# Arena layout and ordering where one layer's expert results are gathered and the next layer's norm begins

A Trainium2 kernel in raw Bass, reviewed for correctness before it was run.

## The reference

~~~python
import math
import numpy as np
import jax
import jax.numpy as jnp
from jax import lax
D_MODEL = 1024
BATCH = 1
SEQ = 256
DEPTH = 2
CTX_LEN = 256
GRID_W = 64
ROPE_BASE = 10000.0
EPS = 1e-6
DA_HEADS = 4
DA_DIM = 64
DA_VDIM = 2 * DA_DIM
Q_BLOCK = 128
SW_HEADS = 8
SW_KV_HEADS = 2
SW_GROUP = SW_HEADS // SW_KV_HEADS
SW_DIM = 64
WINDOW = 128
RT_HEADS = 4
RT_KDIM = 64
RT_VDIM = 128
RT_CHUNK = 128
BRANCH_W = 512
N_BRANCH = 3
SPLIT_SIZES = (
    DA_HEADS * 2 * DA_DIM, DA_HEADS * 2 * DA_DIM, DA_HEADS * DA_VDIM,
    SW_HEADS * SW_DIM, SW_KV_HEADS * SW_DIM, SW_KV_HEADS * SW_DIM,
    RT_HEADS * RT_KDIM, RT_HEADS * RT_KDIM, RT_HEADS * RT_VDIM,
    RT_HEADS * RT_VDIM,
    N_BRANCH * D_MODEL,
)
D_IN = sum(SPLIT_SIZES)
N_EXPERTS = 16
N_GROUPS = 4
EXPERTS_PER_GROUP = N_EXPERTS // N_GROUPS
TOP_K = 2
D_EXPERT = 512
kernel_name = "hybrid_diffusion_trunk_diffattn_swa_retnet_groupmoe"
def rms_norm(x, g):
    xf = x.astype(jnp.float32)
    y = xf * lax.rsqrt(jnp.mean(xf * xf, axis=-1, keepdims=True) + EPS)
    return (y * g.astype(jnp.float32)).astype(x.dtype)
def group_norm_heads(o, g):
    of = o.astype(jnp.float32)
    mu = jnp.mean(of, axis=-1, keepdims=True)
    var = jnp.mean(jnp.square(of - mu), axis=-1, keepdims=True)
    y = ((of - mu) * lax.rsqrt(var + EPS)).reshape(o.shape[0], o.shape[1], -1)
    return (y * g.astype(jnp.float32)).astype(o.dtype)
def adaln(cond, w, b):
    m = jax.nn.silu(cond) @ w + b
    return jnp.split(m[..., None, :], 6, axis=-1)
def modulate(h, shift, scale):
    return h * (1 + scale) + shift
def axial_rope(n_tokens, dim):
    n_rows = n_tokens // GRID_W
    quarter = dim // 4
    inv = ROPE_BASE ** (-jnp.arange(quarter, dtype=jnp.float32) / quarter)
    rows = jnp.repeat(jnp.arange(n_rows, dtype=jnp.float32), GRID_W)
    cols = jnp.tile(jnp.arange(GRID_W, dtype=jnp.float32), n_rows)
    ang = jnp.concatenate([rows[:, None] * inv, cols[:, None] * inv], axis=-1)
    return jnp.cos(ang), jnp.sin(ang)
def apply_rope(x, cos, sin):
    half = x.shape[-1] // 2
    shape = (cos.shape[0],) + (1,) * (x.ndim - 3) + (half,)
    cos, sin = cos.reshape(shape), sin.reshape(shape)
    x1, x2 = x[..., :half], x[..., half:]
    return jnp.concatenate([x1 * cos - x2 * sin, x2 * cos + x1 * sin], axis=-1).astype(x.dtype)
def split_heads(p):
    b, n = p.shape[:2]
    idx = np.cumsum(SPLIT_SIZES)[:-1].tolist()
    aq, ak, av, bq, bk, bv, cq, ck, cv, cg, gates = jnp.split(p, idx, axis=-1)
    return (aq.reshape(b, n, DA_HEADS, 2, DA_DIM), ak.reshape(b, n, DA_HEADS, 2, DA_DIM),
            av.reshape(b, n, DA_HEADS, DA_VDIM),
            bq.reshape(b, n, SW_HEADS, SW_DIM), bk.reshape(b, n, SW_KV_HEADS, SW_DIM),
            bv.reshape(b, n, SW_KV_HEADS, SW_DIM),
            cq.reshape(b, n, RT_HEADS, RT_KDIM), ck.reshape(b, n, RT_HEADS, RT_KDIM),
            cv.reshape(b, n, RT_HEADS, RT_VDIM), cg, gates)
def diff_softmax(q, k, v, lam):
    s = jnp.einsum('bqhmd,bkhmd->bhmqk', q, k).astype(jnp.float32) * (DA_DIM ** -0.5)
    p = jax.nn.softmax(s, axis=-1)
    a = p[:, :, 0] - lam * p[:, :, 1]
    return jnp.einsum('bhqk,bkhe->bqhe', a.astype(v.dtype), v)
def diff_attention_latent(q, k, v, kc, vc, lam):
    b, n = q.shape[:2]
    k_all = jnp.concatenate([kc, k], axis=1)
    v_all = jnp.concatenate([vc, v], axis=1)
    qb = jnp.moveaxis(q.reshape(b, n // Q_BLOCK, Q_BLOCK, DA_HEADS, 2, DA_DIM), 1, 0)
    o = lax.map(lambda blk: diff_softmax(blk, k_all, v_all, lam), qb)
    return jnp.moveaxis(o, 0, 1).reshape(b, n, DA_HEADS, DA_VDIM)
def diff_out(o, g, lam_init):
    o = rms_norm(o, g) * (1 - lam_init)
    return o.reshape(o.shape[0], o.shape[1], -1)
def window_attention_latent(q, k, v, kc, vc, sink):
    b, n = q.shape[:2]
    nb = n // WINDOW
    scale = SW_DIM ** -0.5
    qb = q.reshape(b, nb, WINDOW, SW_KV_HEADS, SW_GROUP, SW_DIM)
    pad = ((0, 0), (WINDOW, WINDOW), (0, 0), (0, 0))
    kp = jnp.pad(k, pad).reshape(b, nb + 2, WINDOW, SW_KV_HEADS, SW_DIM)
    vp = jnp.pad(v, pad).reshape(b, nb + 2, WINDOW, SW_KV_HEADS, SW_DIM)
    kb = jnp.concatenate([kp[:, :-2], kp[:, 1:-1], kp[:, 2:]], axis=2)
    vb = jnp.concatenate([vp[:, :-2], vp[:, 1:-1], vp[:, 2:]], axis=2)
    s_win = jnp.einsum('bnqkgd,bnskd->bnkgqs', qb, kb).astype(jnp.float32) * scale
    qpos = jnp.arange(WINDOW)[:, None]
    spos = jnp.arange(3 * WINDOW)[None, :]
    abs_k = jnp.arange(nb)[:, None, None] * WINDOW - WINDOW + spos
    valid = (jnp.abs(spos - WINDOW - qpos) <= WINDOW)[None] & (abs_k >= 0) & (abs_k < n)
    s_win = jnp.where(valid[None, :, None, None], s_win, -jnp.inf)
    s_ctx = jnp.einsum('bnqkgd,bckd->bnkgqc', qb, kc).astype(jnp.float32) * scale
    s_sink = jnp.broadcast_to(sink.astype(jnp.float32).reshape(1, 1, SW_KV_HEADS, SW_GROUP, 1, 1),
                              s_win.shape[:-1] + (1,))
    p = jax.nn.softmax(jnp.concatenate([s_sink, s_ctx, s_win], axis=-1), axis=-1)
    n_ctx = kc.shape[1]
    p_ctx = p[..., 1:1 + n_ctx].astype(v.dtype)
    p_win = p[..., 1 + n_ctx:].astype(v.dtype)
    o = (jnp.einsum('bnkgqc,bckd->bnqkgd', p_ctx, vc)
         + jnp.einsum('bnkgqs,bnskd->bnqkgd', p_win, vb))
    return o.reshape(b, n, SW_HEADS * SW_DIM)
def window_attention_context(qc, kc, vc, sink):
    b, n = qc.shape[:2]
    qg = qc.reshape(b, n, SW_KV_HEADS, SW_GROUP, SW_DIM)
    s = jnp.einsum('bqkgd,bckd->bkgqc', qg, kc).astype(jnp.float32) * (SW_DIM ** -0.5)
    s_sink = jnp.broadcast_to(sink.astype(jnp.float32).reshape(1, SW_KV_HEADS, SW_GROUP, 1, 1),
                              s.shape[:-1] + (1,))
    p = jax.nn.softmax(jnp.concatenate([s_sink, s], axis=-1), axis=-1)[..., 1:]
    o = jnp.einsum('bkgqc,bckd->bqkgd', p.astype(vc.dtype), vc)
    return o.reshape(b, n, SW_HEADS * SW_DIM)
def retention_scan(q, k, v, log_gamma, state0):
    b, n = q.shape[:2]
    nc = n // RT_CHUNK
    lg = log_gamma.astype(jnp.float32)
    pos = jnp.arange(RT_CHUNK, dtype=jnp.float32)
    diff = pos[:, None] - pos[None, :]
    decay = jnp.where(diff >= 0, jnp.exp(jnp.maximum(diff, 0.0)[None] * lg[:, None, None]), 0.0)
    q_decay = jnp.exp((pos + 1)[:, None] * lg)[..., None]
    k_decay = jnp.exp((RT_CHUNK - 1 - pos)[:, None] * lg)[..., None]
    chunk_decay = jnp.exp(RT_CHUNK * lg)[:, None, None]
    def step(state, xs):
        qc, kc, vc = xs
        inner = jnp.einsum('bqhd,bkhd->bhqk', qc, kc) * decay
        o = (jnp.einsum('bhqk,bkhe->bqhe', inner, vc)
             + jnp.einsum('bqhd,bhde->bqhe', qc * q_decay, state))
        state = state * chunk_decay + jnp.einsum('bkhd,bkhe->bhde', kc * k_decay, vc)
        return state, o
    xs = tuple(jnp.swapaxes(t.astype(jnp.float32).reshape(b, nc, RT_CHUNK, RT_HEADS, -1), 0, 1)
               for t in (q, k * (RT_KDIM ** -0.5), v))
    state, o = lax.scan(step, state0, xs)
    return jnp.swapaxes(o, 0, 1).reshape(b, n, RT_HEADS, RT_VDIM).astype(v.dtype), state
def bi_retention(q, k, v, qc, kc, vc, log_gamma):
    zero = jnp.zeros((q.shape[0], RT_HEADS, RT_KDIM, RT_VDIM), jnp.float32)
    flip = lambda t: jnp.flip(t, axis=1)
    oc_f, st_f = retention_scan(qc, kc, vc, log_gamma[0], zero)
    oc_b, st_b = retention_scan(flip(qc), flip(kc), flip(vc), log_gamma[1], zero)
    ox_f, _ = retention_scan(q, k, v, log_gamma[0], st_f)
    ox_b, _ = retention_scan(flip(q), flip(k), flip(v), log_gamma[1], st_b)
    return ox_f + flip(ox_b), oc_f + flip(oc_b)
def retention_out(o, gate, gn_g):
    return group_norm_heads(o, gn_g) * jax.nn.silu(gate)
def merge_branches(oa, ob, oc, gate_logits, w_branch, w_out):
    ga, gb, gc = jnp.split(jax.nn.sigmoid(gate_logits), N_BRANCH, axis=-1)
    y = ga * (oa @ w_branch[0]) + gb * (ob @ w_branch[1]) + gc * (oc @ w_branch[2])
    return y @ w_out
def token_mixers(hx, hc, cos, sin, w_in, lam_vec, lam_init, subln_g, sink, ret_decay, ret_gn_g,
                 w_branch, w_out, ctx_out):
    aq, ak, av, bq, bk, bv, cq, ck, cv, cg, gates = split_heads(hx @ w_in)
    aqc, akc, avc, bqc, bkc, bvc, cqc, ckc, cvc, cgc, gates_c = split_heads(hc @ w_in)
    aq, ak, bq, bk = (apply_rope(t, cos, sin) for t in (aq, ak, bq, bk))
    lv = lam_vec.astype(jnp.float32)
    lam = jnp.exp(jnp.sum(lv[0] * lv[1])) - jnp.exp(jnp.sum(lv[2] * lv[3])) + lam_init
    log_gamma = jax.nn.log_sigmoid(ret_decay.astype(jnp.float32))
    ret_x, ret_c = bi_retention(cq, ck, cv, cqc, ckc, cvc, log_gamma)
    y_x = merge_branches(diff_out(diff_attention_latent(aq, ak, av, akc, avc, lam), subln_g, lam_init),
                         window_attention_latent(bq, bk, bv, bkc, bvc, sink),
                         retention_out(ret_x, cg, ret_gn_g), gates, w_branch, w_out)
    if not ctx_out:
        return y_x, None
    y_c = merge_branches(diff_out(diff_softmax(aqc, akc, avc, lam), subln_g, lam_init),
                         window_attention_context(bqc, bkc, bvc, sink),
                         retention_out(ret_c, cgc, ret_gn_g), gates_c, w_branch, w_out)
    return y_x, y_c
def grouped_moe(h, router_w, router_b, w_gate, w_up, w_down):
    scores = jax.nn.sigmoid((h @ router_w).astype(jnp.float32))
    biased = scores + router_b.astype(jnp.float32)
    grouped = biased.reshape(biased.shape[:-1] + (N_GROUPS, EXPERTS_PER_GROUP))
    group_score = lax.top_k(grouped, TOP_K)[0].sum(-1)
    best = jnp.argmax(group_score, axis=-1)
    in_group = (best[..., None] == jnp.arange(N_GROUPS))[..., None]
    masked = jnp.where(in_group, grouped, -jnp.inf).reshape(biased.shape)
    _, idx = lax.top_k(masked, TOP_K)
    w = jnp.take_along_axis(scores, idx, axis=-1)
    w = w / jnp.sum(w, axis=-1, keepdims=True)
    combine = jnp.einsum('bnk,bnke->bne', w, jax.nn.one_hot(idx, N_EXPERTS, dtype=jnp.float32)).astype(h.dtype)
    out = jnp.zeros_like(h)
    for e in range(N_EXPERTS):
        he = jax.nn.silu(h @ w_gate[e]) * (h @ w_up[e])
        out = out + combine[..., e:e + 1] * (he @ w_down[e])
    return out
def setup_inputs(seed: int = 0) -> dict:
    key = jax.random.key(seed)
    ks = jax.random.split(key, 24)
    nrm = lambda k, shape, s: jax.random.normal(k, shape, jnp.float32) * s
    L, D, E, F = DEPTH, D_MODEL, N_EXPERTS, D_EXPERT
    gamma_logit = jnp.log(2.0 ** (5.0 + jnp.arange(RT_HEADS, dtype=jnp.float32)) - 1.0)
    return {
        "x": nrm(ks[0], (BATCH, SEQ, D), 1.0),
        "c": nrm(ks[1], (BATCH, D), 1.0),
        "ctx": nrm(ks[2], (BATCH, CTX_LEN, D), 1.0),
        "c_ctx": nrm(ks[3], (D,), 1.0),
        "w_ada": nrm(ks[4], (L, D, 6 * D), 0.5 * D ** -0.5),
        "b_ada": nrm(ks[5], (L, 6 * D), 0.01),
        "norm_mix_g": 1.0 + nrm(ks[6], (L, D), 0.05),
        "norm_ffn_g": 1.0 + nrm(ks[7], (L, D), 0.05),
        "w_in": nrm(ks[8], (L, D, D_IN), D ** -0.5),
        "diff_lambda": nrm(ks[9], (L, 4, DA_DIM), 0.1),
        "diff_subln_g": 1.0 + nrm(ks[10], (L, DA_VDIM), 0.05),
        "swa_sink": nrm(ks[11], (L, SW_HEADS), 0.5),
        "ret_decay": gamma_logit + nrm(ks[12], (L, 2, RT_HEADS), 0.1),
        "ret_gn_g": 1.0 + nrm(ks[13], (L, RT_HEADS * RT_VDIM), 0.05),
        "w_branch": nrm(ks[14], (L, N_BRANCH, BRANCH_W, D), BRANCH_W ** -0.5),
        "w_out": nrm(ks[15], (L, D, D), D ** -0.5),
        "router_w": nrm(ks[16], (D, E), D ** -0.5),
        "router_b": nrm(ks[17], (E,), 0.01),
        "w_exp_gate": nrm(ks[18], (L, E, D, F), D ** -0.5),
        "w_exp_up": nrm(ks[19], (L, E, D, F), D ** -0.5),
        "w_exp_down": nrm(ks[20], (L, E, F, D), F ** -0.5),
        "final_g": 1.0 + nrm(ks[21], (D,), 0.05),
    }
def reference(x, c, ctx, c_ctx, w_ada, b_ada, norm_mix_g, norm_ffn_g, w_in, diff_lambda, diff_subln_g,
              swa_sink, ret_decay, ret_gn_g, w_branch, w_out, router_w, router_b, w_exp_gate, w_exp_up,
              w_exp_down, final_g):
    cos, sin = axial_rope(x.shape[1], DA_DIM)
    for l in range(DEPTH):
        ctx_out = l < DEPTH - 1
        lam_init = 0.8 - 0.6 * math.exp(-0.3 * l)
        sh1, sc1, g1, sh2, sc2, g2 = adaln(c, w_ada[l], b_ada[l])
        csh1, csc1, cg1, csh2, csc2, cg2 = adaln(c_ctx, w_ada[l], b_ada[l])
        hx = modulate(rms_norm(x, norm_mix_g[l]), sh1, sc1)
        hc = modulate(rms_norm(ctx, norm_mix_g[l]), csh1, csc1)
        y_x, y_c = token_mixers(hx, hc, cos, sin, w_in[l], diff_lambda[l], lam_init, diff_subln_g[l],
                                swa_sink[l], ret_decay[l], ret_gn_g[l], w_branch[l], w_out[l], ctx_out)
        x = x + g1 * y_x
        hx2 = modulate(rms_norm(x, norm_ffn_g[l]), sh2, sc2)
        x = x + g2 * grouped_moe(hx2, router_w, router_b, w_exp_gate[l], w_exp_up[l], w_exp_down[l])
        if ctx_out:
            ctx = ctx + cg1 * y_c
            hc2 = modulate(rms_norm(ctx, norm_ffn_g[l]), csh2, csc2)
            ctx = ctx + cg2 * grouped_moe(hc2, router_w, router_b, w_exp_gate[l], w_exp_up[l], w_exp_down[l])
    return rms_norm(x, final_g)
_drawn_inputs = setup_inputs
def setup_inputs(seed=0):
    import zlib
    import numpy as np
    out = dict(_drawn_inputs(seed))
    spreads = {}
    factors = {'swa_sink': 8.0}
    for name, (base, spread) in spreads.items():
        noise = np.random.default_rng([zlib.crc32(name.encode()), seed]).standard_normal(out[name].shape)
        drawn = base * np.exp(spread * noise) if base else spread * noise
        out[name] = jnp.asarray(drawn.astype(out[name].dtype))
    for name, factor in factors.items():
        out[name] = (out[name] * factor).astype(out[name].dtype)
    return out
~~~

## The kernel before

This version failed with a data race:

~~~text
RaceCondition: Single-core race (core 0)
WRITE(arena) without proper synchronization with prior op READ(arena) that updates mods_out to 48, but this WRITE only waited on mods_out >= 32. Both are SDMA packets (numbered per (queue, engine) ring, over the whole run, in the order their producers registered them): prior is packets on HWDGE queue of Activation (qActDynamicHW) engines 0,1,2,3 (#26 on engine 0); current is packets on SWDGE queue 0 (qPoolDynamic) engines 0,1,2,3,4,5,6,7,8,9,10,11,12,13,14,15 (#48 on engine 0): different DMA queues, and nothing but a waited semaphore orders packets across queues. Remedy: wait the earlier DMA's [cut]
Prior Instruction I-4999 : ACT DMACopy wait:S[mods_row_ready]>=6 out=[dt.float32@mod_rows_set+8192:[[512, 4], [2048, 2], [1, 512]]] in=[dt.float32@arena_set+10240:[[802816, 4], [512, 2], [1, 512]]] queue=qActDynamicHW mode=Copy oob_is_err=True cce_op=AluOpType.bypass single_packet=False ant_dge_precooked=False  update:S[mods_out]+=16
Current Instruction I-7857 :  PL DMACopy out=[dt.float32@arena_set+10240:[[25088, 128], [1, 1024]]] in=[dt.float32@moe_results_set:[[1024, 2048], [1, 1024]], dt.int32@dest_i_set+7:[[8, 128], [1, 1]], R[Pool_last_index_7855]] queue=qPoolDynamic mode=Copy oob_is_err=True cce_op=AluOpType.bypass single_packet=False ant_dge_precooked=False  update:S[results_of_tile3_in]+=16
~~~

Parts that the change does not touch are left out, as marked.

~~~python
import math
from contextlib import ExitStack
import numpy as np
import concourse.bass as bass
from concourse import mybir
ALU = mybir.AluOpType
ACT = mybir.ActivationFunctionType
AX = mybir.AxisListType
F32 = mybir.dt.float32
BF16 = mybir.dt.bfloat16
I32 = mybir.dt.int32
P = 128
D = 1024
KD = D // P
SEQ = 256
CTX = 256
TOK = CTX + SEQ
NT = TOK // P
XT = CTX // P
DEPTH = 2
GRID_W = 64
EPS = 1e-6
HD = 64
SCALE = HD ** -0.5
DA_H, SW_H, SW_KV, RT_H = 4, 8, 2, 4
WINDOW = P
BW = 512
KB = BW // P
EXPERTS = 16
GROUPS = 4
FE = 512
KF = FE // P
COLS = 256
RING = 6
TILE = KD * COLS
CAP = 128
ROUNDS = TOK // CAP
NEG = -1e30
MODS = 6 * KD
AQ, AK, AV, BQ, BK, BV, CQ, CK, CV, CG, GATES = (int(v) for v in np.cumsum(
    [0, 512, 512, 512, 512, 128, 128, 256, 256, 512, 512]))
W_IN_TILES = GATES // COLS
ADA_GROUPS = 3
ADA_TILES = ADA_GROUPS * KD
ADA_W = MODS * P // ADA_GROUPS
DIRECT = 8
C_ID, C_COS, C_SIN, C_PERM, C_TRI, C_ONE, C_MUP, C_MLO, C_E, C_PRI, C_END = (int(v) for v in np.cumsum(
    [0, P, SEQ, SEQ, P, P, P, P, P, EXPERTS, EXPERTS]))
TAB = 384
# ... lines 50 to 95 left out
        add(("ada", 0, j))
    for l in range(DEPTH):
        ada = iter(range(DIRECT if l == 0 else 0, ADA_TILES))
        for j in range(W_IN_TILES):
            add(("in", l, j))
            if l == 0:
                for _ in range(ada_after(j) - ada_after(j - 1)):
                    add(("ada", 0, next(ada)))
        ada = iter(range(ADA_TILES))
        for b in BRANCH_ORDER:
            for quarter in range(4):
                add(("branch", l, 4 * b + quarter))
                add(("gate", l, 4 * b + quarter))
                if l + 1 < DEPTH:
                    add(("ada", l + 1, next(ada)))
                    add(("ada", l + 1, next(ada)))
        at += at % 2
        for j in range(D // COLS):
            add(("out", l, j))
        first = (at // 2) % 3
        expert_slots.append([(first + j) % 3 for j in range(3)])
        for j in range(3):
            for half in range(2):
                last[2 * expert_slots[l][j] + half] = ("expert", l, j)
        at = 2 * first
    return order, slots, expert_slots
UP_BANK, HID_BANK = (1, 7), (4, 0)
BRANCH_ORDER = (1, 2, 0)
class Steps:
    def __init__(self, engine, sem):
        self.engine, self.sem, self.n = engine, sem, 0
    def __call__(self, instruction):
        self.n += 1
        instruction.then_inc(self.sem, 1)
        self.engine.wait_ge(self.sem, self.n)
class Moe:
    def __init__(self, sem, name):
        self.gate = sem(name + "_gate_ready")
        self.up = sem(name + "_up_ready")
        self.rowsT = sem(name + "_rows_turned")
        self.hidT = sem(name + "_hidden_turned")
        self.down = sem(name + "_down_ready")
        self.silu = sem(name + "_silu_ready")
        self.rowsT_act = sem(name + "_rows_kept_act")
        self.rowsT_dve = sem(name + "_rows_kept_dve")
        self.hid = sem(name + "_hidden_ready")
        self.hidT_kept = sem(name + "_hidden_kept")
        self.y_act = sem(name + "_y_kept_act")
        self.y_dve = sem(name + "_y_kept_dve")
        self.idx = sem(name + "_tokens_in")
        self.rows = sem(name + "_rows_in")
        self.y = sem(name + "_y_out")
def trunk(nc, x, c, ctx, c_ctx, w_ada, b_ada, norm_mix_g, norm_ffn_g, w_in, diff_lambda, diff_subln_g,
          swa_sink, ret_decay, ret_gn_g, w_branch, w_out, router_w, router_b, w_exp_gate, w_exp_up,
          w_exp_down, final_g, consts, ret_consts, out):
    order, slots, expert_slots = weight_tiles()
    place = {key: n for n, key in enumerate(order)}
    ada_v = w_ada.rearrange("l (k p) (g c) -> l g k p c", p=P, g=ADA_GROUPS)
    in_v = w_in.rearrange("l (k p) c -> l p k c", p=P)
    branch_v = w_branch.rearrange("l b (k p) (h c) -> l b h p k c", p=P, c=COLS)
    out_v = w_out.rearrange("l (k p) (h c) -> l h p k c", p=P, c=COLS)
    gate_v = w_exp_gate.rearrange("l e (k p) c -> l e p k c", p=P)
    up_v = w_exp_up.rearrange("l e (k p) c -> l e p k c", p=P)
    down_v = w_exp_down.rearrange("l e (k p) c -> l e p k c", p=P)
    list_d = nc.dram_tensor("slot_tokens", (TOK * EXPERTS, 1), I32, kind="Internal").ap()
    h_d = nc.dram_tensor("moe_rows", (TOK, D), F32, kind="Internal").ap()
    y_d = nc.dram_tensor("moe_results", (TOK * EXPERTS, D), F32, kind="Internal").ap()
    mod_d = nc.dram_tensor("mod_rows", (DEPTH, 2, 2 * ADA_W), F32, kind="Internal").ap()
    list_v = list_d.rearrange("(q e) o -> e q o", e=EXPERTS)
    y_v = y_d.rearrange("(q e) d -> e q d", e=EXPERTS)
    with ExitStack() as stack:
        def sb(name, cols, dt=F32):
            return stack.enter_context(nc.sbuf_tensor(name, [P, cols], dt))
        def sem(name):
            return stack.enter_context(nc.semaphore(name))
        res = sb("residual", NT * D)[:, :].rearrange("p (t d) -> p t d", t=NT)
        hT = sb("hT", KD * TOK)[:, :].rearrange("p (k t) -> p k t", k=KD)
        ring = sb("ring", RING * TILE)
        cst = sb("cst", C_END)
        ret_tab = sb("ret_tab", RT_H * 2 * TAB)[:, :].rearrange("p (h j u) -> p h j u", h=RT_H, j=2)
        mods = sb("mods", DEPTH * 2 * 2 * KD)[:, :].rearrange("p (l c m) -> p l c m", l=DEPTH, c=2)
        gain = sb("gain", DEPTH * 512)[:, :].rearrange("p (l n) -> p l n", l=DEPTH)
        NCOL = DEPTH + DEPTH * KB
        p_col = sb("p_col", NCOL)
        cond = sb("cond", KD * 32)[:, :].rearrange("p (k c) -> p k c", c=32)
        sink = sb("sink", DEPTH * SW_H)
        rbias = sb("rbias", EXPERTS)
        loggam = sb("loggam", DEPTH * 2 * RT_H)
        lgwork = sb("lgwork", 4 * DEPTH * 2 * RT_H)[:, :].rearrange("p (a n) -> p a n", a=4)
        rw = sb("rw", KD * EXPERTS)[:, :].rearrange("p (k e) -> p k e", e=EXPERTS)
        lam = sb("lam", 10)
        eps = sb("eps", 1)
        ss = sb("ss", NT)
        rstd = sb("rstd", NT)
        st = sb("st", 2 * 16)[:, :].rearrange("p (b n) -> p b n", b=2)
        ssh = sb("ssh", NT * 4)[:, :].rearrange("p (t h) -> p t h", t=NT)
        rsh = sb("rsh", NT * 4)[:, :].rearrange("p (t h) -> p t h", t=NT)
        mnh = sb("mnh", NT * 4)[:, :].rearrange("p (t h) -> p t h", t=NT)
        ssc = sb("ssc", NT * 4)[:, :].rearrange("p (t h) -> p t h", t=NT)
        rsc = sb("rsc", NT * 4)[:, :].rearrange("p (t h) -> p t h", t=NT)
        def small(name, inner):
            return sb(name, NT * inner)[:, :].rearrange("p (t e) -> p t e", t=NT)
        score, biased, masked = small("score", EXPERTS), small("biased", EXPERTS), small("masked", EXPERTS)
        first, second = small("first", EXPERTS), small("second", EXPERTS)
        assign = sb("assign", NT * EXPERTS, BF16)[:, :].rearrange("p (t e) -> p t e", t=NT)
        tri_ones = sb("tri_ones", 2 * P, BF16)
        rt_a, rt_b, pairs = small("rt_a", EXPERTS), small("rt_b", EXPERTS), small("pairs", 6 * GROUPS)
        gsum, gsel, gtmp = small("gsum", GROUPS), small("gsel", GROUPS), small("gtmp", GROUPS)
        top, wsel, dest = small("top", 1), small("wsel", 2), small("dest", 2)
        dest_i = sb("dest_i", NT * 2, I32)
        tok_i = sb("tok_i", NT, I32)
        count_i = sb("count_i", 1, I32)
        idx_i = sb("idx_i", 1, I32)
        zero_i = sb("zero_i", TOK * EXPERTS // P, I32)
        ARENA = 25088
        arena = sb("arena", ARENA)
        def region(at, n):
            assert at + n <= ARENA
            return arena[:, at:at + n]
        def chunks(at, k, n=TOK):
            return region(at, k * n).rearrange("p (k t) -> p k t", k=k)
        aqT, akT, bqT, bkT = chunks(0, 4), chunks(2048, 4), chunks(6144, 4), chunks(8192, 2)
        av, bv = chunks(4096, NT, BW), chunks(9216, NT, P)
        cqT, ckT = chunks(9728, 2), chunks(10752, 2)
        cv, cg = chunks(11776, NT, BW), chunks(13824, NT, BW)
        prob = chunks(15872, 2, 1024)
        probT = region(17920, 1024)
        o_tok = [chunks(23040, NT, BW), chunks(18944, NT, BW), chunks(20992, NT, BW)]
        bk_raw = region(19456, TOK)
        rope_tmp = chunks(18944, 2, SEQ)
        oT = [aqT, bqT, chunks(11776, KB)]
        yT = chunks(2048, KD)
        sig = chunks(15872, 2, TOK)
        ytmp = chunks(16896, 2)
        xn = chunks(18944, NT, D)
        junk = region(6144, 512).bitcast(BF16)
        ret_c = region(15872, 8 * TAB).rearrange("p (a u) -> p a u", a=4)
        ret_t = chunks(23040, 2, 2 * TAB)
        lam_in = region(0, DEPTH * 4 * HD)
        lam_t = region(512, DEPTH * 2 * HD)
        rows_in = chunks(1024, 2, P)
        bias_at = ((2048, 13824, 14336), (8192, 8704, 9216))
        mod_at = ((24576, 14848, 15360), (9728, 10240, 10752))
        def bias_rows(l, g, n=1):
            return chunks(bias_at[l][g], n, 512)
        def mod_rows(l, g, n=1):
            return chunks(mod_at[l][g], n, 512)
        scoreT = region(3072, TOK)
        g_row = chunks(23040, 2, D)
        fg_row = region(18944, D)
        ffn_row = chunks(18944, 4, D)
        h_tok = chunks(6144, NT, D)
        junk2 = region(17920, 512).bitcast(BF16)
        rows_e, rowsT_e = region(0, D), chunks(1024, KD, P)
        y_e = region(2048, D)
        mix_tmp = region(16896, D)
        fin_tmp = region(17920, BW)
        y_tok = region(3072, 2 * NT * D).rearrange("p (t c d) -> p t c d", t=NT, c=2)
        silu_e, hid_e, hidT_e = region(14336, FE), region(14848, FE), chunks(15360, KF, P)
        ident = cst[:, C_ID:C_ID + P]
        cosT, sinT = cst[:, C_COS:C_COS + SEQ], cst[:, C_SIN:C_SIN + SEQ]
        perm, ones = cst[:, C_PERM:C_PERM + P], cst[:, C_ONE:C_ONE + P]
        below, every = tri_ones[:, 0:P], tri_ones[:, P:2 * P]
        m_up, m_lo = cst[:, C_MUP:C_MUP + P], cst[:, C_MLO:C_MLO + P]
        e_num, pri = cst[:, C_E:C_E + EXPERTS], cst[:, C_PRI:C_PRI + EXPERTS]
        PARAMS = 7
        PC_SUB, PC_GN = 0, DEPTH
        ps = stack.enter_context(nc.psum_tensor("ps", [P, 8, 512], F32))
        param_in, x_in, const_in, ret_in = sem("param_in"), sem("x_in"), sem("const_in"), sem("ret_in")
        slot_in = [sem(f"slot{s}_in") for s in range(RING)]
        expert_in = [sem(f"expert_{name}_in") for name in ("gate", "up", "down")]
        ada_ready = sem("ada_ready")
        ident_in, cond_in, bias_in = sem("ident_in"), sem("cond_in"), [sem(f"bias{n}_in") for n in range(3)]
        rows_zeroed, mods_row = sem("rows_zeroed"), sem("mods_row_ready")
        eps_set = sem("eps_set")
        cols_turned, cols_kept = sem("cols_turned"), sem("cols_kept")
        cond_ready, lam_ready = sem("cond_ready"), sem("lam_ready")
        lam_exp, gam_ready = sem("lam_exp"), sem("gam_ready")
        mods_a = sem("mods_a_ready")
        mods_turned, mods_out = sem("mods_turned"), sem("mods_out")
        ret_pow, ret_done = sem("ret_pow"), sem("ret_done")
        sq_ready, std_ready, xn_ready = sem("sq_ready"), sem("std_ready"), sem("xn_ready")
        rstd_ready = sem("rstd_ready")
        xn_turned, h_act, h_dve = sem("xn_turned"), sem("h_kept_act"), sem("h_kept_dve")
        proj_ready, proj_act, proj_dve = sem("proj_ready"), sem("proj_kept_act"), sem("proj_kept_dve")
        rot_ready, rope_done, bk_done = sem("rot_ready"), sem("rope_done"), sem("bk_done")
        s_ready, c_masked, b_probs, a_exps = sem("scores_ready"), sem("c_masked"), sem("b_probs"), sem("a_exps")
        b_max, a_max, a_comb = sem("b_max"), sem("a_max"), sem("a_combined")
        t_ready, pt_act, pt_dve = sem("probs_turned"), sem("probs_kept_act"), sem("probs_kept_dve")
        o_ready, o_kept = sem("o_ready"), sem("o_kept")
        fin_sq, fin_std, fin_done = sem("branch_squares"), sem("branch_roots"), sem("branch_normed")
        o_turned, oT_ready = sem("o_turned"), sem("oT_ready")
        gate_ready, br_ready, sig_ready, y_acc = sem("gate_ready"), sem("br_ready"), sem("sig_ready"), sem("y_acc")
        wo_ready, x_mixed = sem("wo_ready"), sem("x_mixed")
        g1_in, ffn_in, g2_in, fg_in = sem("g1_rows_in"), sem("ffn_rows_in"), sem("g2_rows_in"), sem("fg_row_in")
        h2_ready, h2_out, h2_turned = sem("h2_ready"), sem("h2_out"), sem("h2_turned")
        h2_act, h2_dve = sem("h2_kept_act"), sem("h2_kept_dve")
        scores_turned = sem("scores_turned")
        logits, scored, assigned = sem("logits_ready"), sem("scores_of_experts"), sem("assigned")
        placed, dest_ready, count_ready = sem("places_ready"), sem("dest_ready"), sem("count_ready")
        ids_ready, zero_ready, zeroed, listed = sem("ids_ready"), sem("zero_ready"), sem("list_zeroed"), sem("listed")
        picked = [sem(f"results_of_tile{i}_in") for i in range(NT)]
        x_done, f_ready, out_done = sem("x_done"), sem("final_ready"), sem("out_done")
        y_scaled = sem("y_scaled")
        moe = Moe(sem, "moe")
        more = [Moe(sem, f"more{l}") for l in range(DEPTH)]
        more_w = [[sem(f"more{l}_slot{s}_in") for s in range(3)] for l in range(DEPTH)]
        more_go = [sem(f"more{l}_go") for l in range(DEPTH)]
        dve_step, pool_step = sem("dve_step"), sem("pool_step")
        nq = [NT - first_tile(l) for l in range(DEPTH)]
        def roots(l, n):
            return sum(2 + q for q in nq[:l]) + n
        rows_of = [1 if first_tile(l) else 2 for l in range(DEPTH)]
        def before(counts, l):
            return sum(counts[:l])
        def projections(l):
            lo = first_tile(l) * P
            q, k = slice(lo, TOK), slice(0, TOK)
            out = []
            def turned(col, dst, n, toks, keeper):
                for i in range(n):
                    c = col + P * i
                    out.append((c // COLS, "T", c % COLS, P, dst[:, i, :], toks, keeper))
            def rows(col, dst, width, first, keeper):
                for c in range(col, col + width, COLS):
                    w = min(COLS, width)
                    part = dst[:, :, c - col:c - col + w]
                    out.extend((c // COLS, "tok", c % COLS, w, part, t, keeper) for t in range(first, NT))
            turned(AQ, aqT, 4, q, "rope")
            turned(AK, akT, 4, k, "rope")
            rows(AV, av, BW, 0, "dve")
            turned(BQ, bqT, 4, q, "rope")
            out.append((BK // COLS, "T", BK % COLS, P, bk_raw, k, "bk"))
            rows(BV, bv, P, 0, "dve")
            turned(CQ, cqT, 2, q, "dve")
            turned(CK, ckT, 2, k, "dve")
            rows(CV, cv, BW, 0, "dve")
            rows(CG, cg, BW, first_tile(l), "silu")
            return out
        jobs = [projections(l) for l in range(DEPTH)]
        n_act = [sum(j[6] != "dve" for j in js) for js in jobs]
        n_dve = [sum(j[6] == "dve" for j in js) for js in jobs]
        n_rope = [sum(j[6] in ("rope", "bk") for j in js) for js in jobs]
        n_jobs = [len(js) for js in jobs]
        def kept_by(l, i):
            dve = jobs[l][i][6] == "dve"
            own = sum((j[6] == "dve") == dve for j in jobs[l][:i + 1])
            return (proj_dve, before(n_dve, l) + own) if dve else (proj_act, before(n_act, l) + own)
        def attention_units(l):
            q0 = first_tile(l)
            c = [("c", h, s) for s in ((0, XT) if l < DEPTH - 1 else (XT,)) for h in range(RT_H)]
            b = [("b", h, t) for t in range(q0, NT) for h in range(SW_H // 2)]
            a = [("a", h, t) for t in range(q0, NT) for h in range(DA_H)]
            units = []
            for n, pair in enumerate(zip(b, a)):
                if n % 2 == 0:
                    units.append(c[n // 2])
                units += pair
            return units
        units = [attention_units(l) for l in range(DEPTH)]
        n_units = [len(u) for u in units]
        def of_kind(l, i, kind):
            return (sum(u[0] in kind for m in range(l) for u in units[m])
                    + sum(u[0] in kind for u in units[l][:i + 1]))
        def released(eng, l, i):
            kind = units[l][i][0]
            eng.wait_ge({"c": c_masked, "b": b_probs, "a": a_exps}[kind], of_kind(l, i, kind))
        def keys(unit):
            return CTX if unit[2] < XT else TOK
        def slot(n):
            s = slots[n][0]
# ... lines 367 to 375 left out
        GB = 3 * KD
        NORM = 2 * KD
# ... lines 378 to 395 left out
        def _(sp):
# ... lines 397 to 420 left out
            for l in range(DEPTH):
# ... lines 422 to 426 left out
                sp.wait_ge(oT_ready, 12 * (l + 1))
                sp.wait_ge(mods_out, 32 * (l + 1))
                for cnd in conds:
                    mod_row(l, cnd, 2, g_row[:, cnd, :], g1_in)
# ... lines 431 to 822 left out
        def store_mods(act, l):
            act.wait_ge(mods_row, ADA_GROUPS * (l + 1))
            for cnd in range(2):
                act.dma_start(mod_d[l, cnd, :].rearrange("(g c n) -> c g n", g=2, c=4),
                              quarters(mod_rows(l, 1, 2), cnd)).then_inc(mods_out, 16)
        def load_bias(act, l, g, n, done):
            for cnd in range(2):
# ... lines 830 to 832 left out
        def _(act):
# ... lines 834 to 877 left out
            for l in range(DEPTH):
# ... lines 879 to 882 left out
                for cnd in range(2):
                    squares(ready, junk, XT * cnd, XT * (cnd + 1))
                    act.wait_ge(rstd_ready, 2 * l + cnd + 1)
                    for t in range(XT * cnd, XT * (cnd + 1)):
# ... lines 887 to 912 left out
                for i, (wt, form, at, width, dst, tok, keep) in enumerate(jobs[l]):
# ... lines 914 to 917 left out
                    if (l, keep) == (0, "silu") and jobs[l][i - 1][6] != "silu":
                        act.wait_ge(mods_out, 32)
                    if keep == "dve":
                        continue
# ... lines 922 to 1305 left out
                        v = 2 * before(nq, l) + 2 * (t - t0) + half
                        cols = slice(512 * half, 512 * (half + 1))
                        if v >= 2:
                            dve.wait_ge(x_mixed, v - 1)
                        dve.wait_ge(wo_ready, v + 1)
                        step(dve.tensor_tensor(mix_tmp[:, cols], ps[:, 4 + half, :], g_row[:, cnd, cols], ALU.mult))
                        dve.tensor_tensor(res[:, t, cols], res[:, t, cols], mix_tmp[:, cols], ALU.add)\
                           .then_inc(x_mixed, 1)
                    if t > t0:
                        keep_h2(t - 1)
                    dve.wait_ge(std_ready, roots(l, 2 + t - t0 + 1))
                    step(dve.reciprocal(rstd[:, t:t + 1], rstd[:, t:t + 1]))
                    if t == t0:
                        dve.wait_ge(ffn_in, 32 * before(rows_of, l + 1))
                    step(dve.scalar_tensor_tensor(out=h_tok[:, t, :], in0=res[:, t, :], scalar=rstd[:, t:t + 1],
                                                  in1=ffn_row[:, cnd, :], op0=ALU.mult, op1=ALU.mult))
                    dve.tensor_tensor(h_tok[:, t, :], h_tok[:, t, :], ffn_row[:, 2 + cnd, :], ALU.add)\
                       .then_inc(h2_ready, 1)
                keep_h2(NT - 1)
                n = nq[l]
                flat = lambda a: a[:, 0:n, :]
                grp = lambda a: a[:, 0:n, :].rearrange("p t (g e) -> p t g e", g=GROUPS)
                wide_e = (P, n, EXPERTS)
                dve.wait_ge(scores_turned, l + 1)
                turned = ps[:, 5, 0:EXPERTS * n].rearrange("p (t e) -> p t e", e=EXPERTS)
                dve.tensor_copy(flat(score), turned)
                step(dve.tensor_tensor(flat(biased), turned, bc(rbias[:, :].unsqueeze(1), *wide_e), ALU.add))
                b4 = grp(biased)
                p6 = pairs[:, 0:n, :].rearrange("p t (g e) -> p t g e", g=GROUPS)
                at = 0
                for d in (1, 2, 3):
                    step(dve.tensor_tensor(p6[:, :, :, at:at + 4 - d], b4[:, :, :, 0:4 - d], b4[:, :, :, d:4], ALU.add))
                    at += 4 - d
                step(dve.tensor_reduce(flat(gsum), p6, AX.X, ALU.max))
                first_of(dve, step, bc, flat(gsum), flat(gsel), flat(gtmp), top[:, 0:n, :], pri[:, EXPERTS - GROUPS:EXPERTS], n, GROUPS)
                sel = bc(flat(gsel).unsqueeze(3), P, n, GROUPS, 4)
                step(dve.tensor_tensor(grp(masked), b4, sel, ALU.mult))
                step(dve.tensor_scalar(flat(gtmp), flat(gsel), -NEG, NEG, ALU.mult, ALU.add))
                step(dve.tensor_tensor(grp(masked), grp(masked), bc(flat(gtmp).unsqueeze(3), P, n, GROUPS, 4), ALU.add))
                first_of(dve, step, bc, flat(masked), flat(first), flat(rt_a), top[:, 0:n, :], pri, n, EXPERTS)
                step(dve.scalar_tensor_tensor(out=flat(masked), in0=flat(first), scalar=4 * NEG, in1=flat(masked),
                                              op0=ALU.mult, op1=ALU.add))
                first_of(dve, step, bc, flat(masked), flat(second), flat(rt_a), top[:, 0:n, :], pri, n, EXPERTS)
                dve.tensor_tensor(flat(assign), flat(first), flat(second), ALU.add).then_inc(assigned, 1)
                for j, chosen in ((0, first), (1, second)):
                    step(dve.tensor_tensor(flat(rt_a), flat(score), flat(chosen), ALU.mult))
                    step(dve.tensor_reduce(wsel[:, 0:n, j:j + 1], flat(rt_a), AX.X, ALU.add))
                step(dve.tensor_tensor(top[:, 0:n, :], wsel[:, 0:n, 0:1], wsel[:, 0:n, 1:2], ALU.add))
                step(dve.reciprocal(top[:, 0:n, :], top[:, 0:n, :]))
                step(dve.tensor_tensor(wsel[:, 0:n, :], wsel[:, 0:n, :], bc(top[:, 0:n, :], P, n, 2), ALU.mult))
                dve.wait_ge(placed, l + 1)
                step(dve.scalar_tensor_tensor(out=flat(rt_b), in0=ps[:, 5, 0:EXPERTS * n].rearrange(
                    "p (t e) -> p t e", e=EXPERTS), scalar=float(EXPERTS), in1=bc(e_num.unsqueeze(1), *wide_e),
                    op0=ALU.mult, op1=ALU.add))
                for j, chosen in ((0, first), (1, second)):
                    step(dve.tensor_tensor(flat(rt_a), flat(rt_b), flat(chosen), ALU.mult))
                    step(dve.tensor_reduce(dest[:, 0:n, j:j + 1], flat(rt_a), AX.X, ALU.add))
                dve.tensor_copy(dest_i[:, 0:2 * n], dest[:, 0:n, :].rearrange("p t j -> p (t j)")).then_inc(dest_ready, 1)
                step(dve.tensor_reduce(top[:, 0, 0:1], ps[:, 5, 64:64 + EXPERTS], AX.X, ALU.max))
                dve.tensor_copy(count_i[:, :], top[:, 0, 0:1]).then_inc(count_ready, 1)
                def keep_rows(m, k):
                    dve.wait_ge(m.rowsT, k)
                    dve.tensor_copy(rowsT_e[:, 4:8, 0:CAP], ps[:, 3, :].rearrange("p (k t) -> p k t", k=4)[:, :, 0:CAP])\
                       .then_inc(m.rowsT_dve, 1)
                def expert(m, k, next_rows, y_before):
                    dve.wait_ge(m.silu, k)
                    for half in range(2):
                        c = slice(256 * half, 256 * (half + 1))
                        dve.wait_ge(m.up, k * 2 - 1 + half)
                        dve.tensor_tensor(hid_e[0:CAP, c], silu_e[0:CAP, c], ps[0:CAP, UP_BANK[half], 0:256], ALU.mult)\
                           .then_inc(m.hid, 1)
                    for half in range(2):
                        dve.wait_ge(m.hidT, k * 2 - 1 + half)
                        dve.tensor_copy(hidT_e[:, 2 * half:2 * half + 2, 0:CAP],
                                        ps[:, HID_BANK[half], 0:256].rearrange("p (k t) -> p k t", k=2)[:, :, 0:CAP])\
                           .then_inc(m.hidT_kept, 1)
                    if next_rows:
                        keep_rows(m, k + 1)
                    dve.wait_ge(m.down, k * 2)
                    if y_before is not None:
                        dve.wait_ge(m.y, y_before)
                    dve.tensor_copy(y_e[0:CAP, 512:1024], ps[0:CAP, 6, :]).then_inc(m.y_dve, 1)
                k0 = EXPERTS * l
                keep_rows(moe, k0 + 1)
                expert(moe, k0 + 1, True, 16 * k0 if k0 else None)
                with dve.Fori(1, EXPERTS - 1) as e:
                    expert(moe, e + (k0 + 1), True, e * 16 + 16 * k0)
                expert(moe, k0 + EXPERTS, False, 16 * (k0 + EXPERTS - 1))
                largest = dve.value_load(count_i[0:1, 0:1], min_val=0, max_val=TOK)
                with dve.If(largest > CAP):
                    dve.wait_ge(moe.y, 16 * EXPERTS * (l + 1))
                    with dve.Fori(0, EXPERTS) as e:
                        with dve.Fori(1, ROUNDS) as r:
                            k = e * (ROUNDS - 1) + r
                            keep_rows(more[l], k)
                            expert(more[l], k, False, None)
                            dve.wait_ge(more[l].y, k * 16)
                dve.wait_ge(g2_in, 16 * before(rows_of, l + 1))
                for i in range(n):
                    t, cnd = t0 + i, int(t0 + i >= XT)
                    dve.wait_ge(picked[i], 32 * (l + 1))
                    dve.wait_ge(y_scaled, before(nq, l) + i + 1)
                    y1, y2 = y_tok[:, i, 0, :], y_tok[:, i, 1, :]
                    step(dve.scalar_tensor_tensor(out=y2, in0=y2, scalar=wsel[:, i, 1:2], in1=y1,
                                                  op0=ALU.mult, op1=ALU.add))
                    step(dve.tensor_tensor(y2, y2, g_row[:, cnd, :], ALU.mult))
                    dve.tensor_tensor(res[:, t, :], res[:, t, :], y2, ALU.add).then_inc(x_done, 1)
                    if l + 1 < DEPTH and i == XT:
                        inverse_roots(l + 1, 0)
            dve.wait_ge(fg_in, 16)
            for t in range(XT, NT):
                dve.wait_ge(std_ready, roots(DEPTH, t - XT + 1))
                step(dve.reciprocal(rstd[:, t:t + 1], rstd[:, t:t + 1]))
                dve.scalar_tensor_tensor(out=h_tok[:, t, :], in0=res[:, t, :], scalar=rstd[:, t:t + 1],
                                         in1=fg_row, op0=ALU.mult, op1=ALU.mult).then_inc(f_ready, 1)
        @block.gpsimd
        def _(pool):
            pool.memset(cond[:, :, :], 0).then_inc(rows_zeroed, 1)
            pool.memset(bias_rows(0, 0)[:, 0, :], 0).then_inc(rows_zeroed, 1)
            pool.memset(gain[:, :, :], 0).then_inc(rows_zeroed, 1)
            pool.memset(bias_rows(0, 1, 2), 0).then_inc(rows_zeroed, 1)
            pool.memset(zero_i[:, :], 0).then_inc(zero_ready, 1)
            pool.iota(tok_i[:, :], pattern=[[P, NT]], base=0, channel_multiplier=1).then_inc(ids_ready, 1)
            pool.wait_ge(zero_ready, 1)
            pool.dma_start(list_d.rearrange("(p n) o -> p (n o)", p=P), zero_i[:, :]).then_inc(zeroed, 16)
            pool.wait_ge(ids_ready, 1)
            pool.wait_ge(zeroed, 16)
            def gather(m, k, rows):
                pool.dma_start(idx_i[0:CAP, :], rows, allow_slow_non_contiguous=True).then_inc(m.idx, 16)
                pool.wait_ge(m.idx, k * 16)
                pool.sem_inc(pool_step, 1)
                pool.indirect_dma_start(out=rows_e[0:CAP, :], out_offset=None, in_=h_d,
                                        in_offset=bass.IndirectOffsetOnAxis(ap=idx_i[0:CAP, 0:1], axis=0))\
                    .then_inc(m.rows, 16)
            def pick(l, results):
                for i in range(nq[l]):
                    for j in range(2):
                        pool.indirect_dma_start(out=y_tok[:, i, j, :], out_offset=None, in_=results,
                                                in_offset=bass.IndirectOffsetOnAxis(
                                                    ap=dest_i[:, 2 * i + j:2 * i + j + 1], axis=0))\
                            .then_inc(picked[i], 16)
            for l in range(DEPTH):
                t0 = first_tile(l)
                pool.wait_ge(dest_ready, l + 1)
                for t in range(nq[l]):
                    for j in range(2):
                        pool.indirect_dma_start(out=list_d, in_=tok_i[:, t0 + t:t0 + t + 1], in_offset=None,
                                                out_offset=bass.IndirectOffsetOnAxis(
                                                    ap=dest_i[:, 2 * t + j:2 * t + j + 1], axis=0)).then_inc(listed, 16)
                pool.wait_ge(listed, 32 * before(nq, l + 1))
                pool.wait_ge(h2_out, 16 * before(nq, l + 1))
                k0 = EXPERTS * l
                gather(moe, k0 + 1, list_v[0, 0:CAP, :])
                with pool.Fori(1, EXPERTS) as e:
                    pool.wait_ge(moe.rowsT, e + k0)
                    gather(moe, e + (k0 + 1), list_v[e, 0:CAP, :])
                pool.wait_ge(moe.y, 16 * EXPERTS * (l + 1))
                largest = pool.value_load(count_i[0:1, 0:1], min_val=0, max_val=TOK)
                with pool.If(largest > CAP):
                    with pool.Fori(0, EXPERTS) as e:
                        with pool.Fori(1, ROUNDS) as r:
                            k = e * (ROUNDS - 1) + r
                            pool.wait_ge(more_go[l], k)
                            gather(more[l], k, list_d.rearrange("(r q e) o -> r e q o", e=EXPERTS, q=CAP)[r, e])
                            pool.wait_ge(more[l].y, k * 16)
                    pick(l, y_d)
                with pool.Else():
                    pick(l, y_d[0:CAP * EXPERTS, :])
                pool.nop()
def first_of(dve, step, bc, values, chosen, tmp, top, priority, n, width):
    shape = (P, n, width)
    step(dve.tensor_reduce(top, values, AX.X, ALU.max))
    step(dve.tensor_tensor(tmp, values, bc(top, *shape), ALU.is_equal))
    step(dve.tensor_tensor(tmp, tmp, bc(priority.unsqueeze(1), *shape), ALU.mult))
    step(dve.tensor_reduce(top, tmp, AX.X, ALU.max))
    step(dve.tensor_tensor(chosen, tmp, bc(top, *shape), ALU.is_equal))
_INS = ['x', 'c', 'ctx', 'c_ctx', 'w_ada', 'b_ada', 'norm_mix_g', 'norm_ffn_g', 'w_in', 'diff_lambda', 'diff_subln_g',
        'swa_sink', 'ret_decay', 'ret_gn_g', 'w_branch', 'w_out', 'router_w', 'router_b', 'w_exp_gate', 'w_exp_up',
        'w_exp_down', 'final_g']
def kernel(**inputs):
    import numpy as _np
    import concourse.bacc as _bacc
    from concourse import mybir as _mybir
    from concourse.bass_utils import run_bass_kernel_spmd as _run
    nc = _bacc.Bacc("TRN2", target_bir_lowering=False, num_devices=1)
    arrays, args = {}, []
    values = [(name, _np.ascontiguousarray(inputs[name])) for name in _INS]
    values += list(zip(("consts", "ret_consts"), shape_constants()))
    for name, a in values:
        arrays[f"in_{name}"] = a
        args.append(nc.dram_tensor(f"in_{name}", a.shape, _mybir.dt.from_np(a.dtype), kind="ExternalInput").ap())
    out = nc.dram_tensor("out_0", (1, SEQ, D), F32, kind="ExternalOutput").ap()
    trunk(nc, *args, out)
    r = _run(nc, [arrays], core_ids=[0])
    return r.results[0]["out_0"]
~~~

## The change

The arena is shared by phases that overlap in time at the end of a layer. The change makes Pool hold the gather of expert results in layer 0 until both stores of the next layer's modulation rows have completed, because the result tiles cover those rows. It also moves the scratch output of the pre-mixer squares to columns outside the result tiles, so ScalarE can start the next layer's norm on finished tiles while VectorE still combines later ones.

~~~diff
--- before.py
+++ after.py
@@ -227,9 +227,9 @@
         yT = chunks(2048, KD)
         sig = chunks(15872, 2, TOK)
         ytmp = chunks(16896, 2)
         xn = chunks(18944, NT, D)
-        junk = region(6144, 512).bitcast(BF16)
+        junk = region(12288, 512).bitcast(BF16)
         ret_c = region(15872, 8 * TAB).rearrange("p (a u) -> p a u", a=4)
         ret_t = chunks(23040, 2, 2 * TAB)
         lam_in = region(0, DEPTH * 4 * HD)
         lam_t = region(512, DEPTH * 2 * HD)
@@ -1437,8 +1437,10 @@
                 pool.indirect_dma_start(out=rows_e[0:CAP, :], out_offset=None, in_=h_d,
                                         in_offset=bass.IndirectOffsetOnAxis(ap=idx_i[0:CAP, 0:1], axis=0))\
                     .then_inc(m.rows, 16)
             def pick(l, results):
+                if l + 1 < DEPTH:
+                    pool.wait_ge(mods_out, 32 * (l + 2))
                 for i in range(nq[l]):
                     for j in range(2):
                         pool.indirect_dma_start(out=y_tok[:, i, j, :], out_offset=None, in_=results,
                                                 in_offset=bass.IndirectOffsetOnAxis(
~~~

## The check

The check is the build for the chip, then a run in the instruction-level simulator with its race detector on. The run must end, and the outputs must be finite and agree with the reference within bounds. The ways it can end:

A. it passes
B. a data race: two accesses to the same memory (SBUF, PSUM or DRAM) that nothing orders, a PSUM bank conflict among them
C. a semaphore race: a wait that different increments can meet, or an increment or clear that is not ordered with a wait and can change what the wait sees
D. deadlock or hang: instructions wait on each other for ever, whether the build finds the cycle, the simulator stops, or the run times out
E. NaN or inf turns up in an output or on the way
F. wrong values: finite, but they differ from the reference by more than the check allows
G. a read of memory that was never written or still holds another tile's data, or an access out of bounds
H. the build refuses the kernel: no space, an operand or instruction that the hardware rules do not allow, or a check of the builder such as low-precision accumulation
I. the chip stops the program with an error

## The review, before the run

**The reported race.** `y_tok = region(3072, 2 * NT * D)` covers columns 3072 to 11264. Tile 3, j=1 starts at 3072 + 7·1024 = 10240. `mod_rows(1, 1, 2)` starts at `mod_at[1][1]` = 10240 and holds 2·512 columns, so the two coincide. The reader is the DMA in `store_mods(act, 1)` and the writer is the last gather of `pick`.

Each `store_mods` call issues two DMAs of 16, so `mods_out` reaches 32 after layer 0 and 64 after layer 1. `pool.wait_ge(mods_out, 32 * (l + 2))` asks for 64 at l=0, the total that will ever be posted, so no partial count can satisfy it. At l=1 the guard skips the wait, and no further rows exist. `pick` is traced in both `If` and `Else`, so both paths carry the wait. Later writers of 10240..11264 (VectorE combining, layer 1 `cqT` and `ckT`) come after `picked`, which is posted by gathers issued after the wait.

**Deadlock.** The new wait is safe only if ScalarE issues `store_mods(act, 1)` without needing a pick. The call site is hidden. In the failing run that store was the prior access and the last pick the current one. It needs `mods_row` >= 6, and the layer 1 ada tiles are interleaved with layer 0's branch tiles. It therefore most likely stands before the MoE in ScalarE's stream. A store placed after `y_scaled` would hang, but that is improbable.

**Semaphore reuse.** ScalarE waits `mods_out` >= 32 at the first `silu` job of layer 0, so layer 1's stores cannot help to meet that value. SP's layer 0 wait is unchanged.

**Other prior users under the picks.** `mod_rows(1, 0)` (9728..10240) and `bias_rows(1, ·)` (8192..9728) also lie under `y_tok`. The earlier picks that cover them were not flagged. The stores that read `h_tok` are covered by Pool's wait on `h2_out`, and `y_e` by its wait on `moe.y`.

**The old scratch.** Columns 6144..6656 lay in `y_tok` tile 1, j=1. If ScalarE squares residual tile 0 after its `x_done`, VectorE may still be reading tile 1's second result there. Moving the scratch is a real repair, also for a final norm if that uses `junk`.

**The new scratch.** 12288..12800 holds 512 fp32 words, or 1024 bf16, the width of one residual tile. It lies in `cv` tile 1 and in `oT[2]` chunk 1, both at 11776..13824.
- Layer 0 start: the named start-up regions (`bias_at[0]`, `mod_at[0]`, `lam_in`, `rows_in`, `ret_c`, `ret_t`) all miss it.
- VectorE writes `cv` later. It must first pass the `std_ready` waits for both condition groups to form `rstd`, and those roots follow the squares.
- Layer 1 squares come after `x_done`. VectorE posts that after `wo_ready`, so TensorE has finished reading `cv` and `oT[2]`.
- During the MoE, 11264..14336 is unused: `y_tok` ends at 11264 and `silu_e` starts at 14336.

**Place of least trust.** Hidden ScalarE code might use `junk` in the branch norms, where 12288 would damage `oT[2]`. At 6144 it would have hit `bqT` or `oT[1]` in the same phase, so such a use is unlikely. `fin_tmp` exists for that stage.

**Transition and layer 1.** The failing run stopped before layer 1, so unseen races may remain there. With tile 3 still being combined, ScalarE writes `junk` and `xn` (18944 upward). Neither meets `y_tok` or `g_row` (23040 upward). The first projection `AQ` covers image tokens only, so it needs tile 3. `inverse_roots(l + 1, 0)` at i == XT needs only finished context tiles and ScalarE work fed by `picked`.

**Numerics, shapes.** No arithmetic changes, and the bitcast and width are as before.

Chances: A 75%, B 11%, C 2%, D 4%, E 1%, F 4%, G 1%, H 1%, I 1%.

Forecast: A

## The result

The version passed the check. It also gave the right result on a Trainium2 chip.

## Why

**The reported race.** The earlier run fixes the two sides. `y_tok = region(3072, 2 * NT * D)` puts tile 3, j=1 at 3072 + 7·1024 = 10240, and `mod_rows(1, 1, 2)` begins at `mod_at[1][1]` = 10240 with 2·512 columns. The two ranges are the same 1024 columns. The reader was a DMA of `store_mods` for layer 1, and the writer was the last gather of layer 0's `pick`. The gather had a view of `mods_out` of only 32.

**What orders them now.** Each `store_mods` call posts 2·16, so layer 0 ends at 32 and layer 1 at 64. Pool runs `pool.wait_ge(mods_out, 32 * (l + 2))` before its first gather of results in layer 0, which is a wait for 64. That is everything both layers will ever post, so every engine of both stores has finished. In layer 1 the guard skips the wait, since there are no further rows to protect.

**The near slip.** The tool says the prior op takes the semaphore to 48, which suggests a wait for 48. The other condition's store shares the semaphore and reads the same columns. The message lists engines 0 to 3 for the store. The Trainium skill's "DMA: Bandwidth & Descriptors" says that a hardware-generated DMA on k engines has the remaining 16 − k increments written at once. If the second store also uses four engines, issuing both lifts the count to 32 + 12 + 12 = 56 before any data has moved. A wait for 48 would then pass early; 64 cannot. That variant was not run.

**No cycle.** Pool waits for `moe.y`, then for 64, then gathers. ScalarE's store waits for `act.wait_ge(mods_row, ADA_GROUPS * (l + 1))`, which is 6. The call site is left out above. The earlier run shows the first layer 1 store issued before the last gather, but that alone would allow a call between the first gather and the last. The passing run ended, so no such dependence exists on the path it took. Had the store followed `y_scaled` or `picked` of layer 0, Pool and ScalarE would have waited on each other for ever.

**The moved scratch.** At 6144 `junk` covered the first 512 words of tile 1's second result in `y_tok`. At 12288 it lies past the end of `y_tok` (11264) and before `silu_e` (14336). The price is an overlap with `cv` tile 1 and with chunk 1 of `oT[2]`, and `cv` is kept by VectorE (`rows(CV, cv, BW, 0, "dve")`). The old place was rewritten as `bqT`, whose keeper is "rope", which `n_act` counts for ScalarE.

The order across engines comes from the data. `turned(AQ, aqT, 4, q, "rope")` leads the job list and needs the normed image tiles, so all squares come before it, and `CV` comes later in the list. At the start of layer 1, finished residual tiles are announced by `x_done`, which VectorE posts after its `wo_ready` waits; if ScalarE's wait, left out above, is on that post, TensorE has already read `cv` and `oT[2]`. A scratch placed in columns 3072 to 11264 would have kept the overlap with the results.

**Not settled.** No run separates the two edits. The earlier run stopped at the `mods_out` race, so whether the old `junk` also raced is not shown; it depends on what `ready` waits for. The flagged gather read 2048 rows, which is `CAP * EXPERTS`, so that run took the `Else` path in layer 0. No run above shows the overflow path.

## On a chip

The simulator pass covers the inputs it was run on and its own model of DMA timing, and by itself says nothing of how early a count rises on silicon; the wait for the full 64 fits what the skill's "DMA: Bandwidth & Descriptors" says, that only the full count of a DMA means all its data has landed. This version also gave the right result on a Trainium2 chip, which removes the doubt for that run. Nothing shown covers inputs that send more than `CAP` tokens to one expert on the chip.

## The review in hindsight

The forecast was right. Two steps decided it. The first was the count: "asks for 64 at l=0, the total that will ever be posted, so no partial count can satisfy it". The second was the use of the failing run to judge the deadlock, with the remaining doubt stated as a hidden call site instead of being closed by assertion. The search through the column ranges for `junk` at 12288 also found both new neighbours, `cv` and `oT[2]`, and gave an order for each.

One sentence claims more than the evidence: "Moving the scratch is a real repair". It hangs on the condition in the sentence before it, that squares of tile 0 may start while tile 1 is still being combined, and no run above flagged the old place. The review also traced `pick` in both branches but did not read from the message that the gather's 2048 rows mean the `Else` branch ran; the overflow path stays without evidence. It also counts `y_e` among the regions under the picks, though `y_e` (2048 to 3072) ends where `y_tok` begins.

## What to carry to other kernels

When a buffer is reused after a DMA has read it, check that the value waited for cannot be reached before that read is done, counting the early increments of every DMA on that semaphore that may have been issued by then, and do not take it from the value one of them is said to reach; the skill's DMA page explains why a smaller count can be met early. Then place the new wait and the awaited post in their engines' code order and check that the post needs nothing that follows the wait. When scratch memory moves, list every region that covers its new columns, note which engine writes each, and find the dependence that orders them, since a move can turn same-engine reuse into cross-engine reuse.
